# A change to a kernel

A Trainium2 kernel in raw Bass. Each change is traced through the code before it is run; then its result is given, and at the end why.

## The inputs

From the reference program:

~~~python
D_MODEL = 1024
BATCH = 1
SEQ = 256
DEPTH = 2
HEAD_DIM = 64
NSA_HEADS = 6
NSA_KV_GROUPS = 2
NSA_REP = NSA_HEADS // NSA_KV_GROUPS
N_BRANCH = 3
CMP_LEN = 32
CMP_STRIDE = 16
CMP_HIDDEN = 2 * HEAD_DIM
SEL_BLOCK = 64
SEL_TOP_N = 16
WINDOW = 512
NSA_Q_BLOCK = 32
MLA_HEADS = 5
MLA_Q_RANK = 256
MLA_KV_RANK = 128
MLA_NOPE_DIM = 64
MLA_ROPE_DIM = 32
MLA_V_DIM = 64
ATTN_Q_BLOCK = 128
RET_HEADS = 5
RET_CHUNK = 128
ROPE_THETA = 500000.0
PARTIAL_ROPE_DIM = HEAD_DIM // 4
RET_THETA = 10000.0
D_FF = 4 * D_MODEL
NORM_EPS = 1e-6
NEG_INF = -1e30
FORCE_SCORE = 1e9
NSA_Q_W = NSA_HEADS * HEAD_DIM
NSA_KV_W = NSA_KV_GROUPS * HEAD_DIM
NSA_GATE_W = NSA_HEADS * N_BRANCH
MLA_OUT_W = MLA_HEADS * MLA_V_DIM
RET_W = RET_HEADS * HEAD_DIM
MIX_WIDTH = NSA_Q_W + MLA_OUT_W + RET_W
IN_SIZES = (NSA_Q_W, NSA_KV_W, NSA_KV_W, NSA_KV_W, NSA_KV_W, NSA_KV_W, NSA_KV_W, NSA_GATE_W,
            MLA_Q_RANK, MLA_KV_RANK, MLA_ROPE_DIM, RET_W, RET_W, RET_W, RET_W)
CONV_K = 3
def setup_inputs(seed=0):
    out = dict(first_inputs(seed))
    for name, value in second_inputs(seed + 1).items():
        if name != "x":
            out[name + "_2"] = value
    return out
def setup_inputs(seed=0):
    import zlib
    import numpy as np
    out = dict(_drawn_inputs(seed))
    spreads = {}
    factors = {'cmp_pos_k': 8.0,
     'mla_q_norm': 8.0,
     'mla_kv_norm': 8.0,
     'ret_gn_gain': 6.011,
     'pool_scale_2': 3.314,
     'q_norm_w_2': 8.0,
     'k_norm_w_2': 8.0}
    for name, (base, spread) in spreads.items():
        noise = np.random.default_rng([zlib.crc32(name.encode()), seed]).standard_normal(out[name].shape)
        drawn = base * np.exp(spread * noise) if base else spread * noise
        out[name] = __import__('jax').numpy.asarray(drawn.astype(out[name].dtype))
    for name, factor in factors.items():
        out[name] = (out[name] * factor).astype(out[name].dtype)
    return out
~~~

## The kernel

This version passes the check below. Parts that the changes do not touch are left out, as marked.

~~~python
import concourse.bass as bass
from concourse import mybir
from contextlib import ExitStack
import numpy as np
F32 = mybir.dt.float32
I32 = mybir.dt.int32
F32R = mybir.dt.float32r
ALU = mybir.AluOpType
ACT = mybir.ActivationFunctionType
AX = mybir.AxisListType
P = 128
D = 1024
S = 256
TT = S // P
KC = D // P
# ... lines 16 to 24 left out
F1 = D_FF1 // P
# ... lines 26 to 46 left out
def _up_tiles():
    out = []
    for j in range(F1 // 2):
# ... lines 50 to 80 left out
def last_user(tiles, t, half):
    kind, j = tiles[t]
    n = 2 * j + half if isinstance(j, int) else None
# ... lines 84 to 89 left out
    if kind in ("wout", "up", "gate", "mix"):
        return {"wout": "wo", "up": "up", "gate": "g", "mix": "A"}[kind] + str(n)
    if kind == "gu":
        return ("gt", "up")[half] + str(j)
    if kind == "down":
        k = F1 if tiles is TILES1 else F2
        m = 8 * n + 7
        return f"dn{m // k}" + (f".{m % k}" if m % k != k - 1 else "")
    return (kind, j)[half]
def split_units(tiles):
    return [(t, half, last_user(tiles, t, half)) for t, (kind, _) in enumerate(tiles) if kind not in WHOLE
            for half in range(2)]
# ... lines 102 to 106 left out
def down_steps(kf):
    out = []
    for n in range(KC):
        for k in range(kf):
            if (n * kf + k) % 8 == 7 and k < kf - 1:
# ... lines 112 to 131 left out
def order1():
# ... lines 133 to 145 left out
    out += [f"mt{c}" for c in range(KC)] + [f"wo{n}" for n in range(KC)] + ["ss2"]
    out += [f"up{n}" for n in range(F1)]
    return out + down_steps(F1)
# ... lines 149 to 157 left out
def order2():
# ... lines 159 to 171 left out
    out += [f"wo{n}" for n in range(KC)] + ["ss2"]
# ... lines 173 to 205 left out
N_CONST = _place(CONSTS, [("ident", 128), ("rotp", 128), ("rotm", 128), ("rotr", 128), ("half", 128), ("ones", 128),
# ... lines 207 to 214 left out
def constants():
# ... lines 216 to 219 left out
    def rotation(starts, half):
        m = np.zeros((P, P), np.float32)
        for s in starts:
            for i in range(half):
                m[s + half + i, s + i] = -1.0
                m[s + i, s + half + i] = 1.0
# ... lines 226 to 231 left out
    put("half", (i[:, None] // HD == i[None, :] // HD).astype(np.float32))
# ... lines 233 to 244 left out
    e16, e32, e64 = (np.arange(0, d, 2, dtype=np.float32) / np.float32(d) for d in (16, 32, 64))
    power = lambda base, e: np.power(base, e.astype(np.float64)).astype(np.float32)
    one = np.float32(1.0)
    for s in (0, 64):
        inv[s:s + 16, 0] = np.tile(one / power(5e5, e16), 2)
        inv[s:s + 64, 2] = np.tile(one / power(1e4, e64), 2)
        inv[s:s + 16, 3] = np.tile(power(5e5, -e16), 2)
    inv[64:96, 1] = np.tile(one / power(5e5, e32), 2)
    put("inv", inv)
    g = np.log(1.0 - 2.0 ** (-5.0 - np.arange(RET_HEADS)))
    diff = (np.arange(S)[None, :] - i[:, None])[:, None, :]
    put("decay", np.where(diff >= 0, np.exp(np.maximum(diff, 0) * g[None, :, None]), 0.0) * HD ** -0.5)
    win = np.array([[2, 8], [4, 16]])
    w = win[i // HD]
    put("invc", 1.0 / np.minimum(np.arange(S)[None, None, :] + 1, w[:, :, None]))
    return c
def trn_kernel(nc, consts, vec1, vec2, once, pos, xin, stream, out):
    ctx = ExitStack()
    with ctx:
        def sb(name, shape, dt=F32):
            return ctx.enter_context(nc.sbuf_tensor(name, shape, dt))
        def bank(name):
            return ctx.enter_context(nc.psum_tensor(name, [P, 512], F32))
        def sem(name):
            return ctx.enter_context(nc.semaphore(name))
        cst = sb("cst", [P, N_CONST])
        v1all = sb("v1all", [P, LAYERS, N_V1])
        v1 = sb("v1", [P, N_V1])
        v2all = sb("v2all", [P, LAYERS, N_V2])
        v2 = sb("v2", [P, N_V2])
        onc = sb("onc", [P, N_ONCE])
        trig = sb("trig", [P, 2, 4, S])
        ring = sb("ring", [P, RING, TILE])
        x = sb("x", [P, KC, S])
# ... lines 279 to 293 stand in the diff
        ny = sb("ny", [P, 2, S])
        nt2 = sb("nt2", [P, 2, S])
        rstd2 = sb("rstd2", [P, 2, S])
        nt, rstd = nt2[:, 0, :], rstd2[:, 0, :]
        tcs = sb("tcs", [P, 2, S])
        tss = sb("tss", [P, 2, S])
        tc, ts = tcs[:, 0, :], tss[:, 0, :]
        tmp4 = [tcs[:, 0, :], tcs[:, 1, :], tss[:, 0, :], tss[:, 1, :]]
        sq_in = work[:, 0:KC * S].rearrange("p (c s) -> p c s", c=KC)
        sq_h = nc.alloc_sbuf_tensor_at("sq_h", [P, KC, S], F32, offset=h_at)
        cursor = [0]
        def piece(*shape):
            n = 1
            for s_ in shape:
                n *= s_
            a = work[:, cursor[0]:cursor[0] + n]
            cursor[0] += n
            assert cursor[0] <= WORK
            if len(shape) == 2:
                a = a.rearrange("p (a b) -> p a b", a=shape[0])
            elif len(shape) == 3:
                a = a.rearrange("p (a b c) -> p a b c", a=shape[0], b=shape[1])
            return a
        rope1 = piece(11, S)
        tokm = piece(TT, TM1)
        qm = piece(MLA_HEADS, S)
        km = piece(MLA_HEADS, S)
        vm = piece(TT, 320)
        hid = piece(2, 32)
        gel = piece(3, 64)
        kcT = piece(NP16)
        grep = piece(2, 96)
        vbd = piece(384)
        pc = piece(192)
# ... lines 328 to 344 left out
        y1H = rounded("y1H", BIG + 8192, 4)
        y1L = rounded("y1L", BIG + 9216, 4)
        y2H = rounded("y2H", BIG + 0, 4)
        y2L = rounded("y2L", BIG + 1024, 4)
        modall = sb("modall", [P, LAYERS, 48])
        mod = sb("mod", [P, 48])
        mods = sb("mods", [P, 3, KC])
        adac = sb("adac", [P, 48])
        cb2 = onc[:, KC:KC + D]
        sm = sb("sm", [P, 2, 384])
        pr = sb("pr", [P, 2, 384])
        prT = sb("prT", [P, 2, 384])
        latsq3 = pr[:, :, :].rearrange("p a b -> p (a b)").rearrange("p (c s) -> p c s", c=3)
        nmax = sb("nmax", [P, NH1, 2])
        psumv = sb("psumv", [P, NH1, 2])
        coef = sb("coef", [P, NH1, 2])
# ... lines 361 to 378 left out
        def V1(name, i=None):
            at, w = VEC1[name]
            return v1[:, at:at + w] if i is None else v1[:, at + i:at + i + 1]
        def V2(name, i=None):
            at, w = VEC2[name]
            return v2[:, at:at + w] if i is None else v2[:, at + i:at + i + 1]
# ... lines 385 to 390 left out
        x_ready = sem("x_ready")
# ... lines 392 to 490 left out
        def _(sp):
# ... lines 492 to 503 left out
            def rest(tiles, turns, units, lo_base, layer, first):
                for t in range(RING, len(tiles)):
                    wait_free(tiles, turns, units, lo_base, layer, t - RING)
                    load(t % RING, first + t)
            def ahead(tiles, turns, units, lo_base, layer, first):
                n = len(tiles)
                for t in range(n - RING, n):
                    wait_free(tiles, turns, units, lo_base, layer, t)
                    load(t % RING, first + n + t % RING)
# ... lines 513 to 519 left out
                rest(TILES2, A2, SU2, LO2, layer, layer * T2 + LAYERS * T1)
                ahead(TILES2, A2, SU2, LO2, layer, layer * T2 + LAYERS * T1)
            rest(TILES2, A2, SU2, LO2, LAYERS - 1, (LAYERS - 1) * T2 + LAYERS * T1)
            for c in range(0, KC, 2):
                sp.wait_ge(x_ready, X_FINAL + c + 2)
                sp.dma_start(out[:, c:c + 2, :], x[:, c:c + 2, :]).then_inc(stored, 16)
            sp.wait_ge(stored, 16 * KC // 2)
        @block.tensor
        def _(pe):
            for b in range(BANKS):
                pe.sem_inc(acc_drained[b], 1)
            pe.wait_ge(inputs_in, 16 * 5)
            state = {}
            def enter(turns, layer, tiles, visits_base, units, lo_base):
                state.update(turns=turns, layer=layer, next=0, tiles=tiles, visits=visits_base, units=units,
                             lo_base=lo_base, unit=0)
            def open_acc(name):
                tn = state["turns"]
                assert tn.turn[name] == state["next"], name
                state["next"] += 1
                pe.wait_ge(acc_drained[tn.bank(name)], tn.free(name, state["layer"]))
                return acc[tn.bank(name)]
            def tile(kind, j):
                t = state["tiles"].index((kind, j))
                slot = t % RING
                n = len([u for u in range(len(state["tiles"])) if u % RING == slot])
                pe.wait_ge(got[slot], state["layer"] * (16 * n) + 16 * (state["visits"][slot] + t // RING + 1))
                return ring[:, slot, :]
            def next_unit():
                u = state["unit"]
                state["unit"] += 1
                pe.wait_ge(lo_ready, state["layer"] * len(state["units"]) + (state["lo_base"] + u + 1))
                return wH[:, u % SPLIT, :], wL[:, u % SPLIT, :]
            def split_product(out, w, y, first, last):
# ... lines 554 to 559 stand in the diff
                wh, wl = blocks(next_unit())
                a = open_acc(name)
                for c in range(KC):
                    if h_base is not None:
# ... lines 564 to 570 stand in the diff
                for t in range(TT):
                    a = open_acc(f"{kind}{j}{t}")
                    for c in range(KC):
                        wh, wl = (v[:, c % 4, 0:n] for v in parts[c // 4])
                        hh, hl = hH[:, c, t * P:(t + 1) * P], hL[:, c, t * P:(t + 1) * P]
                        last = split_product(a[:, 0:n], (hh, hl), (wh, wl), c == 0, c == KC - 1)
                    last.then_inc(acc_full, 1)
                    if (kind, j, t) == ("tm", 0, 0):
                        rot1("r4")
            def down(kf, ready, base):
                wh = wl = None
                for n in range(KC):
                    a = open_acc(f"dn{n}")
                    for k in range(kf):
                        m = n * kf + k
                        if m % 8 == 0:
# ... lines 587 to 594 stand in the diff
            def sum_squares(name, base):
                sq = sq_in if name == "ss2" else sq_h
                a = open_acc(name)
                for c in range(KC):
                    if c % 2 == 0:
                        pe.wait_ge(sq_ready, base + c // 2 + 1)
                    last = pe.matmul(a[:, 0:S], C("ones"), sq[:, c, :], start=c == 0, stop=c == KC - 1)
                last.then_inc(acc_full, 1)
            def rotate(name, m, src, rows=slice(0, P)):
                a = open_acc("rot_" + name)
                pe.matmul(a[rows, 0:S], m, src, start=True, stop=True).then_inc(acc_full, 1)
            def drained(name):
                tn = state["turns"]
                pe.wait_ge(acc_drained[tn.bank(name)], tn.drained(name, state["layer"]))
            def attention(head, n, base, filler):
                L = state["layer"]
                for i in range(n + 2):
                    if i < n:
                        q, k, _ = head(i)
                        pe.wait_ge(s_drained, L * n + (base + i + 1))
                        b = ps_s[i % 2]
                        pe.matmul(b[:, 0:P], q[:, 0:P], k[:, 0:P], start=True, stop=True)
                        pe.matmul(b[:, P:3 * P], q[:, P:S], k, start=True, stop=True).then_inc(s_full, 1)
                    if 1 <= i <= n:
                        j = i - 1
                        pe.wait_ge(p_ready, L * n + (base + j + 1))
                        pe.wait_ge(pt_copied, L * n + (base + j + 1))
                        for c in range(3):
                            last = pe.transpose(ps_t[:, c * P:(c + 1) * P], pr[:, j % 2, c * P:(c + 1) * P], C("ident"))
                        last.then_inc(pt_full, 1)
                    if i >= 2:
                        j = i - 2
                        _, _, v = head(j)
                        pe.wait_ge(pt_copied, L * n + (base + j + 2))
# ... lines 629 to 637 left out
            hs = lambda c: (hH[:, c, :], hL[:, c, :])
            with pe.Fori(0, LAYERS) as L:
# ... lines 640 to 776 left out
                for n in range(KC):
                    project(f"wo{n}", hs)
                sum_squares("ss2", L * 8 + 4)
                for n in range(F1):
                    project(f"up{n}", hs, KC if n == 0 else None)
                down(F1, a_ready, 0)
            enter(AF, 0, TILES2, VISITS2, SU2, LO2)
            sum_squares("ssf", LAYERS * 8)
            with pe.Fori(0, LAYERS) as L:
                enter(A2, L, TILES2, VISITS2, SU2, LO2)
                sum_squares("ss1", L * 8 + Q2)
                for i, u in enumerate(STEPS2):
# ... lines 789 to 792 left out
                    if i in SQUARES_AT:
# ... lines 794 to 796 left out
                        pe.matmul(a[:, :], C("half"), sq2[:, 2 * b:2 * b + 2, :], start=True, stop=True).then_inc(acc_full, 1)
# ... lines 798 to 823 left out
                for n in range(KC):
                    wh, wl = blocks(next_unit())
                    for name, first, k in (("P", 0, 2), ("C", 2, 2), ("A", 4, 4)):
                        a = open_acc(f"{name}{n}")
                        for c in range(first, first + k):
                            yh, yl = (y1H, y1L) if c < 4 else (y2H, y2L)
                            last = split_product(a[:, 0:S], (wh[:, c, :], wl[:, c, :]), (yh[:, c % 4, :], yl[:, c % 4, :]),
                                                 c == first, c == first + k - 1)
                        last.then_inc(acc_full, 1)
                for n in range(KC):
                    project(f"wo{n}", hs, merged_base=0 if n == 0 else None)
# ... lines 835 to 842 left out
        def _(act):
# ... lines 844 to 853 left out
            act.activation(ada_t, cb2, ACT.Tanh, scale=0.5).then_inc(ctanh, 1)
            own = [0]
            def link(ins):
                own[0] += 1
                ins.then_inc(act_step, 1)
                act.wait_ge(act_step, own[0])
# ... lines 860 to 870 left out
            def round_h(count):
                for c in range(KC):
                    act.wait_ge(h_pre, count + (c + 1))
                    act.activation(hH[:, c, :], tmp4[c % 4], ACT.Copy).then_inc(hh_ready, 1)
            def out_and_norm(first_unit, x_count, tn, L):
                for n in range(KC):
                    feed(first_unit + n + 1 + SPLIT)
                    if n % 2 == 1:
                        act.wait_ge(x_ready, x_count + (n + 1))
# ... lines 880 to 884 left out
            def feed(count):
                tn, L = fed["tn"], fed["L"]
                for u in range(fed["next"], min(count, len(fed["units"]))):
                    t, half, _ = fed["units"][u]
                    slot = t % RING
                    if half == 0:
# ... lines 891 to 894 left out
                    act.activation(wH[:, u % SPLIT, :], ring[:, slot, half * UNIT:(half + 1) * UNIT], ACT.Copy)\
                        .then_inc(hi_ready, 1)
                    fed["next"] = u + 1
            def estimate(tn, name, L, i):
                act.wait_ge(acc_drained[tn.bank(name)], tn.drained(name, L))
                link(act.activation(ny[:, i, :], nv[:, i, :], ACT.Ln))
                act.activation(ny[:, i, :], ny[:, i, :], ACT.Exp, scale=-0.5).then_inc(y_ready, 1)
            def down_squares(steps, x_count):
                release = {name: u for u, (_, _, name) in enumerate(fed["units"]) if name.startswith("dn")}
                for name in steps:
                    if "." not in name and int(name[2:]) % 2 == 1:
                        n = int(name[2:])
                        act.wait_ge(x_ready, x_count + (n + 1))
# ... lines 908 to 922 left out
            with act.Fori(0, LAYERS) as L:
# ... lines 924 to 943 left out
                act.activation(gate, tokm[:, :, GT:GT + 18], ACT.Exp, scale=-1.0).then_inc(gexp, 1)
                def behind(i):
                    if i == 3:
                        act.wait_ge(ge, L * 2 + 1)
                        act.activation(gel[:, 1, 0:60], gel[:, 1, 0:60], ACT.Exp, scale=-2.0 * GELU_C).then_inc(ge, 1)
# ... lines 949 to 951 left out
                    if i == 8:
                        act.activation(rgx_(), tokm[:, :, RG:RG + 320], ACT.Tanh, scale=0.5).then_inc(gexp, 1)
# ... lines 954 to 969 left out
                    if i == 16:
                        act.wait_ge(gn_v, L + 1)
                        link(act.activation(gnst[:, 3, :], gnst[:, 2, :], ACT.Ln))
                        act.activation(gnst[:, 3, :], gnst[:, 3, :], ACT.Exp, scale=-0.5).then_inc(gn_y, 1)
                attention(NH1, 0, L, behind)
                feed(24 + SPLIT // 2)
                for c in range(KC):
                    a = full(A1, f"mt{c}", L)
                    act.activation(hH[:, c, :], a[:, 0:S], ACT.Copy).then_inc(tH_ready, 1)
# ... lines 979 to 981 left out
                for n in range(F1):
                    a = full(A1, f"up{n}", L)
                    if n >= 4:
                        act.wait_ge(a_ready, L * F1 + (n - 3))
# ... lines 986 to 988 left out
                    act.wait_ge(up_squared, L * F1 + (n + 1))
                    act.activation(aH[:, n, :], tmp4[n % 4], ACT.Copy).then_inc(aH_ready, 1)
                    feed(32 + n + 1 + SPLIT)
                down_squares(down_steps(F1), L * (2 * KC) + KC)
                end_layer()
            estimate(AF, "ssf", 0, 0)
            for i in range(4):
                act.wait_ge(x_ready, LAYERS * 2 * KC + 2 * i + 2)
                square_pair(i, sq_h)
            end_layer()
            with act.Fori(0, LAYERS) as L:
# ... lines 1000 to 1006 left out
                for i, u in enumerate(STEPS2):
# ... lines 1008 to 1020 left out
                    if i in SQUARES_AT:
# ... lines 1022 to 1024 left out
                        act.activation(ny[:], ny[:], ACT.Exp, scale=-0.5).then_inc(y_ready, 1)
                for b in range(2):
                    a = full(A2, f"pw{b}", L)
                    act.activation(y1H[:, b, :], a[:, 0:S], ACT.Identity, scale=V2("pscale", b)).then_inc(ypH_ready, 1)
# ... lines 1029 to 1031 left out
                def gates(i):
                    for n in gates_at(i):
                        take(A2, f"g{n}", L, big[:, n, :], func=ACT.Tanh, scale=0.5)
# ... lines 1035 to 1040 left out
                for n in range(KC):
                    feed(44 + n + 1 + SPLIT)
                    act.wait_ge(mg_ready, L * KC + (n + 1))
                    act.activation(hH[:, n, :], merged[:, n % 4, :], ACT.Copy).then_inc(mgH_ready, 1)
                out_and_norm(52, L * (2 * KC) + X2, A2, L)
                round_h(L * (2 * KC) + (H2 + KC))
                for n in range(F2):
# ... lines 1048 to 1050 left out
                    act.activation(r4[n % 4], a[:, 0:S], ACT.Tanh, scale=0.5).then_inc(tanh_ready, 1)
                    feed(60 + 2 * n + 1 + SPLIT)
                    act.wait_ge(aT_ready, L * F2 + (n + 1))
                    act.activation(aH[:, n, :], pair2[n % 2], ACT.Copy).then_inc(a2H_ready, 1)
# ... lines 1055 to 1058 left out
        def _(dve):
            own = [0]
            def link(ins):
                own[0] += 1
                ins.then_inc(dve_step, 1)
                dve.wait_ge(dve_step, own[0])
# ... lines 1065 to 1068 left out
            TTN, TSC, STT = nc.vector.tensor_tensor, nc.vector.tensor_scalar, nc.vector.scalar_tensor_tensor
# ... lines 1070 to 1082 left out
            link(TSC(k, k, magic, None, ALU.add))
            link(TSC(k, k, magic, None, ALU.subtract))
            link(STT(r, k, -c1, ang, ALU.mult, ALU.add))
            link(STT(r, k, -c2, r, ALU.mult, ALU.add))
            link(STT(r, k, -c3, r, ALU.mult, ALU.add))
            lim = 3.1415925
            TSC(trig[:, 1, :, :], r, lim, -lim, ALU.min, ALU.max).then_inc(trig_arg, 1)
            link(STT(k, r, -1.0, r, ALU.mult, ALU.max))
            TSC(trig[:, 0, :, :], k, -1.0, float(np.pi / 2), ALU.mult, ALU.add).then_inc(trig_arg, 1)
            dve.wait_ge(ctanh, 1)
            link(STT(cb2, ada_t, 1.0, cb2, ALU.add, ALU.mult))
# ... lines 1094 to 1098 left out
            def ada(j, half, L):
                slot = TILES1.index(("ada", j)) % RING
                n = len([u for u in range(T1) if u % RING == slot])
                if half == 0:
                    dve.wait_ge(got[slot], L * (16 * n) + 16 * (TILES1.index(("ada", j)) // RING + 1))
                products = ring[:, slot, half * UNIT:(half + 1) * UNIT]
                STT(products, products, 1.0, cb2, ALU.mult, ALU.mult, accum_out=adac[:, 2 * j + half:2 * j + half + 1])\
                    .then_inc(ada_dve, 1)
            fed = {}
            def feed_layer(tiles, units, lo_base, L):
                fed.update(tiles=tiles, units=units, lo_base=lo_base, L=L, next=0)
            def feed(count):
                for u in range(fed["next"], min(count, len(fed["units"]))):
                    t, half, _ = fed["units"][u]
                    dve.wait_ge(hi_ready, fed["L"] * len(fed["units"]) + (fed["lo_base"] + u + 1))
                    TTN(wL[:, u % SPLIT, :], ring[:, t % RING, half * UNIT:(half + 1) * UNIT],
                        wH[:, u % SPLIT, :].bitcast(F32), ALU.subtract).then_inc(lo_ready, 1)
                    fed["next"] = u + 1
                    kind, j = fed["tiles"][min(t + 1, len(fed["tiles"]) - 1)] if half else fed["tiles"][t - 1]
                    if kind == "ada":
                        ada(j, 1 - half, fed["L"])
            def rest_of(dst, src, hi):
                return TTN(dst, src, hi.bitcast(F32), ALU.subtract)
            def norm_out(gain, shift, count):
                for c in range(KC + 1):
                    if c < KC:
                        last = STT(tmp4[c % 4], x[:, c, :], gain(c), rstd, ALU.mult, ALU.mult)
                        if shift is not None:
                            link(last)
                            last = TSC(tmp4[c % 4], tmp4[c % 4], shift(c), None, ALU.add)
                        last.then_inc(h_pre, 1)
                    if c >= 1:
                        dve.wait_ge(hh_ready, count + c)
                        rest_of(hL[:, c - 1, :], tmp4[(c - 1) % 4], hH[:, c - 1, :]).then_inc(h_ready, 1)
            def last_product(steps, units, turns, L, evac):
                release = {name: u for u, (_, _, name) in enumerate(units) if name.startswith("dn")}
                for name in steps:
                    if "." not in name:
# ... lines 1137 to 1142 stand in the diff
            def refine(i, count, v=None, y=None, t=None, dst=None):
                v = nv[:, i, :] if v is None else v
                y = ny[:, i, :] if y is None else y
                t = nt if t is None else t
                dst = rstd if dst is None else dst
                link(TTN(t, y, y, ALU.mult))
                link(STT(t, v, -0.5, t, ALU.mult, ALU.mult))
                link(STT(dst, t, 1.5, y, ALU.add, ALU.mult))
            def rope(tn, name, L, src, tab, outs, signal, rows=slice(0, P)):
                turn_of_rope[0] ^= 1
                tc, ts = tcs[:, turn_of_rope[0], :], tss[:, turn_of_rope[0], :]
                TTN(tc[rows, :], src, trig[rows, 0, tab, :], ALU.mult)
                a = full(tn, "rot_" + name, L)
                TTN(ts[rows, :], a[rows, 0:S], trig[rows, 1, tab, :], ALU.mult)\
                    .then_inc(acc_drained[tn.bank("rot_" + name)], 1)
                dve.wait_ge(acc_drained[tn.bank("rot_" + name)], tn.drained("rot_" + name, L))
                for dst, part in outs:
                    last = TTN(dst, tc[part, :], ts[part, :], ALU.add)
                last.then_inc(signal, 1)
            def scores(i, n, base, L, scale):
                if i >= 2:
                    dve.wait_ge(p_ready, L * n + (base + i - 1))
                dve.wait_ge(s_full, L * n + (base + i + 1))
                STT(sm[:, i % 2, :], ps_s[i % 2][:, 0:384], scale, C("mask"), ALU.mult, ALU.add).then_inc(s_drained, 1)
                dve.wait_ge(s_drained, L * n + (base + i + 3))
                nc.vector.tensor_reduce(nmax[:, i, 0:1], sm[:, i % 2, 0:P], AX.X, ALU.max, negate=True)
                nc.vector.tensor_reduce(nmax[:, i, 1:2], sm[:, i % 2, P:3 * P], AX.X, ALU.max, negate=True)\
                    .then_inc(nmax_ready, 1)
            with dve.Fori(0, LAYERS) as L:
                own[0] = 0
                nc.vector.tensor_copy(v1[:], v1all[:, L, :]).then_inc(vec_ready, 1)
                dve.wait_ge(vec_ready, L + 1)
                feed_layer(TILES1, SU1, 0, L)
                mean_square(A1, "ss1", L, 0, D)
# ... lines 1177 to 1199 left out
                def shifted(src, j):
# ... lines 1201 to 1205 left out
                    for g in range(2):
                        part = fk[j][:, :, g, :]
# ... lines 1208 to 1210 left out
                        TTN(part[:, 0:8, :], a0, pos_[:, 0:8].unsqueeze(2).to_broadcast([P, 8, N_CMP]), ALU.add)
                        last = TTN(part[:, 8:16, :], a1, pos_[:, 8:16].unsqueeze(2).to_broadcast([P, 8, N_CMP]), ALU.add)
# ... lines 1213 to 1224 left out
                for c in range(2):
                    STT(cqn[:, c, :], raw[:, 7 + c, :], V1("qn", c), rstd, ALU.mult, ALU.mult).then_inc(lat_ready, 1)
                dve.wait_ge(y_ready, L * Y1 + 3)
                refine(1, None)
                STT(cqn[:, 2, :], raw[:, 9, :], V1("kvn", 0), rstd, ALU.mult, ALU.mult).then_inc(lat_ready, 1)
# ... lines 1230 to 1235 left out
                link(TSC(gate, gate, 1.0, None, ALU.add))
                nc.vector.reciprocal(gate, gate).then_inc(gate_ready, 1)
                dve.wait_ge(gate_ready, L + 1)
                def output(i):
# ... lines 1240 to 1242 left out
                    if kind != "mla":
                        b = 3 * hh + (1 if kind == "slc" else 2)
                        link(TTN(coef[:, i, :].unsqueeze(2), coef[:, i, :].unsqueeze(2), gate[:, :, b:b + 1], ALU.mult))
                    dve.wait_ge(o_full, L * NH1 + (i + 1))
                    for t in range(TT):
# ... lines 1248 to 1252 left out
                        else:
                            m = mixed[:, t, 64 * hh:64 * hh + 64]
                            last = STT(m, o, coef[:, i, t:t + 1], m, ALU.mult, ALU.add)
                    last.then_inc(o_drained, 1)
                def decay_scores(hh):
# ... lines 1258 to 1261 left out
                    TTN(w[:, 0:S], a[:, 0:S], decay[:, hh, :], ALU.mult)
                    TTN(w[:, S:S + P], a[:, S:S + P], decay[:, hh, 0:P], ALU.mult).then_inc(rw_ready, 1)
# ... lines 1264 to 1269 left out
                def gelu_argument():
# ... lines 1271 to 1273 left out
                    link(TTN(gu, gx, gx, ALU.mult))
                    link(TSC(gu, gu, 0.044715, 1.0, ALU.mult, ALU.add))
                    TTN(gu, gu, gx, ALU.mult).then_inc(ge, 1)
                def gelu():
                    gu, gd = gel[:, 1, 0:60], gel[:, 2, 0:60]
                    dve.wait_ge(ge, L * 2 + 2)
                    link(TSC(gd, gu, 1.0, None, ALU.add))
                    link(nc.vector.reciprocal(gu, gd))
                    link(nc.vector.memset(hid[:, :, :], 0.0))
                    for j in range(2):
                        last = TTN(hid[:, j, :].rearrange("p (g n) -> p g n", g=2)[:, :, 0:N_CMP],
# ... lines 1285 to 1302 left out
                def mask_values():
                    a = full(A1, "vbd", L)
                    TTN(vbd[0:96, :].rearrange("p (h d) -> p h d", h=NSA_HEADS),
# ... lines 1306 to 1311 left out
                def compressed_softmax():
                    split = lambda v: v.rearrange("p (t g n) -> p g t n", t=TT, g=2)
                    for g in range(2):
                        a = full(A1, f"cs{g}", L)
                        STT(split(pc)[:, g, :, :], a[:, 0:96].rearrange("p (t n) -> p t n", t=TT), HD ** -0.5,
                            split(C("cmask"))[:, g, :, :], ALU.mult, ALU.add).then_inc(acc_drained[A1.bank(f"cs{g}")], 1)
                        dve.wait_ge(acc_drained[A1.bank(f"cs{g}")], A1.drained(f"cs{g}", L))
                    link(nc.vector.tensor_reduce(cst12[:, 0, :], pc3, AX.X, ALU.max))
                    TTN(pc3, pc3, bc(cst12[:, 0, :]), ALU.subtract).then_inc(csub, 1)
                def compressed_weights():
                    dve.wait_ge(cexp, L + 1)
                    link(TTN(pc[:], pc[:], C("ckeep"), ALU.mult))
                    link(nc.vector.tensor_reduce(cst12[:, 1, :], pc3, AX.X, ALU.add))
# ... lines 1325 to 1327 left out
                    link(TTN(cst12[:, 2, :].rearrange("p (t h) -> p t h", t=TT),
                             cst12[:, 2, :].rearrange("p (t h) -> p t h", t=TT), g4[:, :, :, 0], ALU.mult))
                    TTN(pc3, pc3, bc(cst12[:, 2, :]), ALU.mult).then_inc(pc_ready, 1)
                def add_compressed():
                    dve.wait_ge(o_drained, L * NH1 + 11)
                    for t in range(TT):
                        a = full(A1, f"co{t}", L)
                        TTN(mixed[:, t, 0:384], a[:, 0:384], mixed[:, t, 0:384], ALU.add)\
# ... lines 1336 to 1357 left out
                def group_norm(i):
                    if i == 14:
                        dve.wait_ge(acc_drained[A1.bank(f"ro{RET_HEADS - 1}")], A1.drained(f"ro{RET_HEADS - 1}", L))
                        link(nc.vector.tensor_reduce(gnst[:, 0, :], o10, AX.X, ALU.add))
                        link(TSC(gnst[:, 1, :], gnst[:, 0, :], 1.0 / HD, None, ALU.mult))
                    if i == 14:
                        link(TTN(o10, o10, bg(gnst[:, 1, :]), ALU.subtract))
                        link(TTN(s10, o10, o10, ALU.mult))
                    if i == 15:
                        link(nc.vector.tensor_reduce(gnst[:, 4, :], s10, AX.X, ALU.add))
                        TSC(gnst[:, 2, :], gnst[:, 4, :], 1.0 / HD, EPS, ALU.mult, ALU.add).then_inc(gn_v, 1)
                    if i == 12:
                        dve.wait_ge(gexp, L * 2 + 2)
                        link(STT(gx_, gx_, 1.0, tokm[:, :, RG:RG + 320], ALU.add, ALU.mult))
                    if i == 13:
                        link(TTN(gx_, gx_, V1("gn").unsqueeze(1).to_broadcast([P, TT, 320]), ALU.mult))
                    if i == 17:
                        dve.wait_ge(gn_y, L + 1)
                        refine(0, None, gnst[:, 2, :], gnst[:, 3, :], gnst[:, 4, :], gnst[:, 5, :])
                        link(TTN(o10, o10, bg(gnst[:, 5, :]), ALU.mult))
                    if i == 17:
                        link(STT(mixed[:, :, 704:1024], ro_all(0).rearrange("p (t f) -> p t f", t=TT), 0.5, gx_,
                                 ALU.mult, ALU.mult))
                for i in range(NH1 + 2):
                    if i < NH1:
                        scores(i, NH1, 0, L, scale1(i))
                    if i >= 2:
                        output(i - 2)
                    others(i)
                    if i == NH1:
                        feed(24 + SPLIT // 2)
                dve.wait_ge(o_drained, L * NH1 + (NH1 + 1))
                dve.sem_inc(mixed_ready, 1)
                for c in range(KC):
                    dve.wait_ge(tH_ready, L * KC + (c + 1))
                    rest_of(hL[:, c, :], psum_of(A1, f"mt{c}")[:, 0:S], hH[:, c, :])\
                        .then_inc(acc_drained[A1.bank(f"mt{c}")], 1)
# ... lines 1395 to 1401 stand in the diff
                mean_square(A1, "ss2", L, 0, D)
                dve.wait_ge(y_ready, L * Y1 + 4)
                refine(0, None)
                norm_out(lambda c: V1("ln2", c), None, L * (2 * KC) + KC)
                for n in range(F1):
                    dve.wait_ge(aH_ready, L * F1 + (n + 1))
                    rest_of(aL[:, n, :], tmp4[n % 4], aH[:, n, :]).then_inc(a_ready, 1)
# ... lines 1409 to 1415 stand in the diff
                dve.wait_ge(ada_dve, L * (2 * N_ADA) + 2 * N_ADA)
                nc.vector.tensor_copy(modall[:, L, :], adac[:])
                end_layer()
            mean_square(AF, "ssf", 0, 0, D)
            dve.wait_ge(y_ready, YF + 1)
            refine(0, None)
            for c in range(KC):
                STT(x[:, c, :], x[:, c, :], onc[:, c:c + 1], rstd, ALU.mult, ALU.mult).then_inc(x_ready, 1)
            dve.wait_ge(x_ready, X2)
            end_layer()
            with dve.Fori(0, LAYERS) as L:
                own[0] = 0
                nc.vector.tensor_copy(v2[:], v2all[:, L, :]).then_inc(vec_ready, 1)
                dve.wait_ge(vec_ready, L + (LAYERS + 1))
                feed_layer(TILES2, SU2, LO2, L)
                nc.vector.memset(up_[:, :, 0:16], 0.0)
                nc.vector.memset(sw[:, :, 0:16], 0.0)
                nc.vector.memset(cv[:, :, 0:2], 0.0).then_inc(pad_ready, 1)
                link(STT(mod[:], modall[:, L, :], 0.5, V2("bada"), ALU.mult, ALU.add))
                link(STT(mods[:, 0, :], mod[:, 8:16], 1.0, V2("n1"), ALU.add, ALU.mult))
                link(STT(mods[:, 1, :], mod[:, 32:40], 1.0, V2("n2"), ALU.add, ALU.mult))
                link(TSC(mods[:, 2, :], mod[:, 16:24], 0.5, None, ALU.mult))
                mean_square(A2, "ss1", L, 0, D)
                feed(2)
                dve.wait_ge(y_ready, L * Y2N + (Y2 + 1))
                refine(0, None)
                norm_out(lambda c: mods[:, 0, c:c + 1], lambda c: mod[:, c:c + 1], L * (2 * KC) + H2)
                feed(SPLIT)
                pair = lambda v: v.unsqueeze(1).to_broadcast([P, 2, S])
                for i, u in enumerate(STEPS2):
                    if i in SQUARES_AT:
                        name = f"ssp{SQUARES_AT[i]}"
                        a = full(A2, name, L)
                        TSC(nv[:], a[:, :].rearrange("p (a s) -> p a s", s=S), 1.0 / HD, EPS, ALU.mult, ALU.add)\
                            .then_inc(acc_drained[A2.bank(name)], 1)
                    if i in REFINE_AT:
# ... lines 1452 to 1454 left out
                        STT(qk2[:, 2 * b:2 * b + 2, :], raw[:, 2 * b:2 * b + 2, :], V2("qn" if b < 2 else "kn", 0), rstd2[:],
                            ALU.mult, ALU.mult).then_inc(qn2_ready, 1)
                    if i in ROTATE_AT:
# ... lines 1458 to 1461 left out
                        TTN(tcs[:], qk2[:, 2 * b:2 * b + 2, :], pair(trig[:, 0, 3, :]), ALU.mult)
                        name = f"rotp{b}"
                        a = full(A2, name, L)
                        TTN(tss[:], a[:, :].rearrange("p (a s) -> p a s", s=S), pair(trig[:, 1, 3, :]), ALU.mult)\
                            .then_inc(acc_drained[A2.bank(name)], 1)
                        dve.wait_ge(acc_drained[A2.bank(name)], A2.drained(name, L))
                        TTN(qk2[:, 2 * b:2 * b + 2, :], tcs[:], tss[:], ALU.add).then_inc(qk2_ready, 1)
                    if u[:2] == "cc":
# ... lines 1470 to 1474 left out
                        TTN(cv[:, b, 2:2 + S], a[:, 0:S], cu[:, b, :], ALU.mult).then_inc(acc_drained[A2.bank(u)], 1)
                        dve.wait_ge(acc_drained[A2.bank(u)], A2.drained(u, L))
                        link(TSC(tc, cv[:, b, 2:2 + S], V2("conv", 4 + b), None, ALU.mult))
                        link(STT(tc, cv[:, b, 1:1 + S], V2("conv", 2 + b), tc, ALU.mult, ALU.add))
                        link(STT(tc, cv[:, b, 0:S], V2("conv", b), tc, ALU.mult, ALU.add))
                        TTN(yc[:, b, :], tc, cb[:, b, :], ALU.mult).then_inc(ycf_ready, 1)
                    feed(units_before(i + 1) + SPLIT)
                for b in range(2):
                    dve.wait_ge(ypH_ready, L * 2 + (b + 1))
                    STT(y1L[:, b, :], psum_of(A2, f"pw{b}")[:, 0:S], V2("pscale", b), y1H[:, b, :].bitcast(F32),
# ... lines 1485 to 1491 left out
                    dve.wait_ge(o_full, L * NH2 + (LAYERS * NH1 + i + 1))
                    for t in range(TT):
                        last = TSC(ya[:, t, 64 * i:64 * i + 64], ps_o[:, 64 * t:64 * t + 64], coef[:, i, t:t + 1], None, ALU.mult)
                    last.then_inc(o_drained, 1)
                def gates(i):
                    for n in gates_at(i):
                        feed(20 + n + 1 + SPLIT)
                for i in range(NH2 + 2):
                    if i < NH2:
                        scores(i, NH2, LAYERS * NH1, L, HD ** -0.5)
                    if i >= 1:
                        gates(i - 1)
                    if i >= 2:
                        output(i - 2)
                dve.wait_ge(o_drained, L * NH2 + (LAYERS * NH1 + NH2 + 1))
                dve.sem_inc(ya_ready, 1)
                gates(NH2 + 1)
                for c in range(4):
                    dve.wait_ge(tH_ready, L * 4 + (M2 + c + 1))
                    rest_of(y2L[:, c, :], psum_of(A2, f"yt{c}")[:, 0:S], y2H[:, c, :])\
                        .then_inc(acc_drained[A2.bank(f"yt{c}")], 1)
                for n in range(KC + 2):
                    if n < KC:
                        if n >= 2:
                            dve.wait_ge(mg_ready, L * KC + (n - 1))
                        if n >= 4:
                            dve.wait_ge(merged_ready, L * KC + (n - 3))
                        for m, name in enumerate(MIXERS):
                            a = full(A2, f"{name}{n}", L)
                            STT(product(n, m), big[:, KC * m + n, :], 1.0, a[:, 0:S], ALU.add, ALU.mult)\
                                .then_inc(acc_drained[A2.bank(f"{name}{n}")], 1)
                        feed(44 + n + 1 + SPLIT)
                    if n >= 2:
                        dve.wait_ge(mgH_ready, L * KC + (n - 1))
# ... lines 1526 to 1532 stand in the diff
                mean_square(A2, "ss2", L, 0, D)
                dve.wait_ge(y_ready, L * Y2N + (Y2 + 6))
                refine(0, None)
                norm_out(lambda c: mods[:, 1, c:c + 1], lambda c: mod[:, 24 + c:25 + c], L * (2 * KC) + (H2 + KC))
                for n in range(F2):
                    dve.wait_ge(tanh_ready, L * F2 + (n + 1))
                    g = psum_of(A2, f"gt{n}")
                    STT(tmp4[n % 4], r4[n % 4], 1.0, g[:, 0:S], ALU.add, ALU.mult)\
                        .then_inc(acc_drained[A2.bank(f"gt{n}")], 1)
                    feed(60 + 2 * n + 1 + SPLIT)
                    dve.wait_ge(acc_drained[A2.bank(f"gt{n}")], A2.drained(f"gt{n}", L))
                    u = full(A2, f"up{n}", L)
                    STT(pair2[n % 2], tmp4[n % 4], 0.5, u[:, 0:S], ALU.mult, ALU.mult).then_inc(aT_ready, 1)
                    dve.wait_ge(aT_ready, L * F2 + (n + 1))
                    dve.sem_inc(acc_drained[A2.bank(f"up{n}")], 1)
                    feed(60 + 2 * n + 2 + SPLIT)
                    dve.wait_ge(a2H_ready, L * F2 + (n + 1))
# ... lines 1550 to 1556 stand in the diff
                end_layer()
        @block.gpsimd
        def _(pool):
            own = [0]
            def link(ins):
                own[0] += 1
                ins.then_inc(pool_step, 1)
                pool.wait_ge(pool_step, own[0])
            TTN = nc.gpsimd.tensor_tensor
            with pool.Fori(0, LAYERS) as L:
                own[0] = 0
                pool.wait_ge(pad_ready, L + 1)
                w0 = 16
                for b, u in enumerate(("pa", "pb")):
                    pool.wait_ge(acc_drained[A2.bank(u)], A2.drained(u, L))
                    for j in range(2 if b == 0 else 4):
                        src, dst = (up_[:, b, :] if j == 0 else sw[:, (j - 1) % 2 * 2 + 1, :]), sw[:, j % 2 * 2 + 1, :]
                        link(TTN(dst[:, w0:w0 + S], src[:, w0:w0 + S], src[:, w0 - 2 ** j:w0 - 2 ** j + S], ALU.add))
                    lo, hi = sw[:, 1, :], sw[:, 3, :]
                    res = sw[:, 2 * b, w0:w0 + S]
                    TTN(res[0:64, :], lo[0:64, w0:w0 + S], invc[0:64, b, :], ALU.mult)
                    link(TTN(res[64:128, :], hi[64:128, w0:w0 + S], invc[64:128, b, :], ALU.mult))
                    link(TTN(res, res, up_[:, b, w0:w0 + S], ALU.subtract))
                    pool.sem_inc(pooled, 1)
                for n in range(KC):
                    name = f"{MIXERS[-1]}{n}"
                    pool.wait_ge(acc_drained[A2.bank(name)], A2.drained(name, L))
                    mg = product(n, 0)
                    link(TTN(mg, mg, product(n, 1), ALU.add))
                    TTN(mg, mg, product(n, 2), ALU.add).then_inc(mg_ready, 1)
                pool.sem_clear(pool_step)
def _blocks(w):
    k, n = w.shape
    b = np.zeros((P, k // P, P), np.float32)
# ... lines 1591 to 1708 left out
~~~

## The check

Each version is built for the chip and then run in the instruction-level simulator with its race detector on. The run must end, and the outputs must be finite and agree with the reference within bounds. A version can fail by a data race, a semaphore race, a deadlock, NaN or inf, wrong values, a read of memory that it has not written, or a refusal by the build. The simulator fills memory that was never written with NaN and refuses most reads of bytes that still belong to an earlier tile.

## Change 1, to the kernel above

~~~diff
--- before.py
+++ after.py
@@ -279,15 +279,16 @@
         wH = sb("wH", [P, SPLIT, UNIT], F32R)
         wL = sb("wL", [P, SPLIT, UNIT], F32R)
         h_at = nc.sbuf_base
-        hH = sb("hH", [P, KC, S], F32R)
-        hL = sb("hL", [P, KC, S], F32R)
+        hHL = sb("hHL", [P, 2, KC, S], F32R)
+        hH, hL = hHL[:, 0, :, :], hHL[:, 1, :, :]
         BIG = 24 * S
         WORK = F1 * S * 2 - BIG
         region_at = nc.sbuf_base
         region = sb("region", [P, F1 * S * 2])
         def rounded(name, at, k):
             return nc.alloc_sbuf_tensor_at(name, [P, k, S], F32R, offset=region_at + 4 * at)
-        aH, aL = rounded("aH", 0, F1), rounded("aL", F1 * S, F1)
+        aHL = nc.alloc_sbuf_tensor_at("aHL", [P, 2, F1, S], F32R, offset=region_at)
+        aH, aL = aHL[:, 0, :, :], aHL[:, 1, :, :]
         big = region[:, 0:BIG].rearrange("p (c s) -> p c s", s=S)
         work = region[:, BIG:BIG + WORK]
         nv = sb("nv", [P, 2, S])
@@ -554,6 +555,9 @@
                 pe.matmul(out, w[0], y[0], start=first, stop=False)
                 pe.matmul(out, w[0], y[1], start=False, stop=False)
                 return pe.matmul(out, w[1], y[0], start=False, stop=last)
+            def wide_product(out, w, both, first, last):
+                pe.matmul(out[:, :], w[0], both, start=first, stop=False)
+                return pe.matmul(out[:, 0:S], w[1], both[:, 0, :], start=False, stop=last)
             def blocks(parts):
                 return [v.rearrange("p (c n) -> p c n", n=P) for v in parts]
             def project(name, y, h_base=None, merged_base=None):
@@ -564,7 +568,11 @@
                         pe.wait_ge(h_ready, state["layer"] * (2 * KC) + (h_base + c + 1))
                     if merged_base is not None:
                         pe.wait_ge(merged_ready, state["layer"] * KC + (merged_base + c + 1))
-                    last = split_product(a[:, 0:S], (wh[:, c, :], wl[:, c, :]), y(c), c == 0, c == KC - 1)
+                    w = (wh[:, c, :], wl[:, c, :])
+                    if name[:2] == "wo":
+                        last = wide_product(a, w, hHL[:, :, c, :], c == 0, c == KC - 1)
+                    else:
+                        last = split_product(a[:, 0:S], w, y(c), c == 0, c == KC - 1)
                 last.then_inc(acc_full, 1)
             def project_tokens(kind, j, n):
                 parts = [[v.rearrange("p (c n) -> p c n", n=256) for v in next_unit()] for _ in range(2)]
@@ -587,8 +595,7 @@
                             wh, wl = blocks(next_unit())
                         if n == 0:
                             pe.wait_ge(ready, state["layer"] * kf + (base + k + 1))
-                        last = split_product(a[:, 0:S], (wh[:, m % 8, :], wl[:, m % 8, :]), (aH[:, k, :], aL[:, k, :]),
-                                             k == 0, k == kf - 1)
+                        last = wide_product(a, (wh[:, m % 8, :], wl[:, m % 8, :]), aHL[:, :, k, :], k == 0, k == kf - 1)
                         if m % 8 == 7 and k < kf - 1:
                             last.then_inc(acc_full, 1)
                     last.then_inc(acc_full, 1)
@@ -1137,6 +1144,16 @@
                         evac(int(name[2:]))
                     if name in release:
                         feed(release[name] + 1 + SPLIT)
+            def add_halves(a, scale, n):
+                for part in range(2):
+                    half = a[:, part * S:(part + 1) * S]
+                    if scale is None:
+                        last = TTN(x[:, n, :], half, x[:, n, :], ALU.add)
+                    else:
+                        last = STT(x[:, n, :], half, scale, x[:, n, :], ALU.mult, ALU.add)
+                    if part == 0:
+                        link(last)
+                return last
             def mean_square(tn, name, L, i, n):
                 a = full(tn, name, L)
                 TSC(nv[:, i, :], a[:, 0:S], 1.0 / n, EPS, ALU.mult, ALU.add).then_inc(acc_drained[tn.bank(name)], 1)
@@ -1395,7 +1412,7 @@
                 feed(24 + SPLIT)
                 for n in range(KC):
                     a = full(A1, f"wo{n}", L)
-                    TTN(x[:, n, :], a[:, 0:S], x[:, n, :], ALU.add).then_inc(x_ready, 1)
+                    add_halves(a, None, n).then_inc(x_ready, 1)
                     dve.wait_ge(x_ready, L * (2 * KC) + (n + 1))
                     dve.sem_inc(acc_drained[A1.bank(f"wo{n}")], 1)
                     feed(24 + n + 1 + SPLIT)
@@ -1409,7 +1426,7 @@
                     feed(32 + n + 1 + SPLIT)
                 def evac(n):
                     a = full(A1, f"dn{n}", L)
-                    TTN(x[:, n, :], a[:, 0:S], x[:, n, :], ALU.add).then_inc(x_ready, 1)
+                    add_halves(a, None, n).then_inc(x_ready, 1)
                     dve.wait_ge(x_ready, L * (2 * KC) + (KC + n + 1))
                     dve.sem_inc(acc_drained[A1.bank(f"dn{n}")], 1)
                 last_product(down_steps(F1), SU1, A1, L, evac)
@@ -1526,7 +1543,7 @@
                         rest_of(hL[:, n - 2, :], merged[:, (n - 2) % 4, :], hH[:, n - 2, :]).then_inc(merged_ready, 1)
                 for n in range(KC):
                     a = full(A2, f"wo{n}", L)
-                    STT(x[:, n, :], a[:, 0:S], mods[:, 2, n:n + 1], x[:, n, :], ALU.mult, ALU.add).then_inc(x_ready, 1)
+                    add_halves(a, mods[:, 2, n:n + 1], n).then_inc(x_ready, 1)
                     dve.wait_ge(x_ready, L * (2 * KC) + (X2 + n + 1))
                     dve.sem_inc(acc_drained[A2.bank(f"wo{n}")], 1)
                     feed(52 + n + 1 + SPLIT)
@@ -1550,7 +1567,7 @@
                     rest_of(aL[:, n, :], pair2[n % 2], aH[:, n, :]).then_inc(a2_ready, 1)
                 def evac(n):
                     a = full(A2, f"dn{n}", L)
-                    STT(x[:, n, :], a[:, 0:S], mod[:, 40 + n:41 + n], x[:, n, :], ALU.mult, ALU.add).then_inc(x_ready, 1)
+                    add_halves(a, mod[:, 40 + n:41 + n], n).then_inc(x_ready, 1)
                     dve.wait_ge(x_ready, L * (2 * KC) + (X2 + KC + n + 1))
                     dve.sem_inc(acc_drained[A2.bank(f"dn{n}")], 1)
                 last_product(down_steps(F2), SU2, A2, L, evac)
~~~

### Trace

1. The diff, hunk by hunk.
- Hunk 1: `hH`, `hL` become views of one tensor `hHL` [P, 2, KC, S] F32R. `aH`, `aL` become views of `aHL` [P, 2, F1, S] at `region_at`.
- Hunk 2: new `wide_product`: one matmul into `out[:, :]` (512 columns) and one into `out[:, 0:S]`.
- Hunk 3: `project` uses it for names starting "wo", reading `hHL[:, :, c, :]`.
- Hunk 4: `down` uses it, reading `aHL[:, :, k, :]`.
- Hunk 5: new `add_halves` on VectorE: two adds into `x[:, n, :]`, with `link` on `dve_step` between them.
- Hunks 6 to 9: the four evacuations (`wo`, `dn` in A1 and in A2) call it; `x_ready` and `acc_drained` lines stay.

2. Layout of `hHL`. KC·S = 2048 elements, 8192 bytes per half, 16384 in all, as before. `h_at` is read just before the allocation, so `sq_h` [P, KC, S] still covers the first 8192 bytes, which is `hHL[:, 0]`, the hi half. No growth in SBUF.

3. Layout of `aHL`. D_FF = 4096 suggests F1 = 32; the line for `D_FF1` is left out. Old `aL` began at `region_at + 4·F1·S`. Index 1 of `aHL` begins F1·S elements in, the same byte. Total 2·F1·S elements, equal to `region`. In the second stage `down(F2, ...)` reads `aHL[:, :, k, :]` for k < F2; writers are `act.activation(aH[:, n, :], pair2[n % 2], ...)` and `rest_of(aL[:, n, :], ...)`, both views of `aHL`. Writer and reader agree on name and bytes.

4. Does one tensor in place of two widen any access? `aHL[:, :, k, :]` is the pattern [partition][step F1·S, 2][1, 256]: exactly `aH[k]` and `aL[k]`. With F1 = 32 the step is 8192 elements. The Trainium skill, SBUF — State Buffer, says a step of 32768 overflows the 16-bit field; 8192 and 2048 (for `hHL`) fit, and both steps stay inside the partition row. The bytes read equal those `split_product` read.

5. Operand legality of the wide matmul. Moving operand [128, 2, 256] is 512 elements; output `a[:, :]` is [128, 512] fp32. `bank` allocates [P, 512] F32, 2 KiB, one bank. The Trainium skill, TensorE: Matmul & The Clock Gate, gives 128×512 as the moving maximum for all dtypes, so 512 sits on the limit and not over it. Both operands are F32R, as in the old three matmuls. A 3-D moving operand with a flat output already stands in `pe.matmul(a[:, :], C("half"), sq2[:, 2 * b:2 * b + 2, :], ...)`; that one is contiguous and not shown to be F32R, so it does not settle the strided F32R case. The size rule clears only its size here.

6. Arithmetic and written-bits. c = 0: the wide matmul with `start=True` clears the bank's bits and writes columns 0..255 = wh·hi, 256..511 = wh·lo, setting all 512. The narrow one, `start=False`, adds wl·hi on 0..255. c = 3: both add. c = 7: the wide adds with `stop=False`, the narrow adds with `stop=True`. Left half holds Σ(wh·hi + wl·hi), right half Σ wh·lo; their sum is the three old terms. Only one `start=True` per group, so no bits are cleared in mid-group.

7. Does the missing stop on columns 256..511 matter? The Trainium skill, PSUM — Partial Sum Buffer, states that `last_mm` has no observable effect, that a synchronised read within a group is allowed, and that matmuls start and complete in program order. So `last.then_inc(acc_full, 1)` on the narrow matmul fires after the wide one has finished, and the right half is complete when `full(...)` passes. The next `open_acc` of that bank starts with its own `start=True`.

8. Is the right half of an `acc` bank free for `wo` and `dn`? `open_acc` waits on `acc_drained[tn.bank(name)]` and returns the whole bank. Earlier users of columns above 256, `co`, `rotp` and `ssp` among them, release through the same semaphore. The new reader of the right half must end before release: the part-1 add carries `.then_inc(x_ready, 1)`, then `dve.wait_ge(x_ready, ... + n + 1)`, then `sem_inc(acc_drained)`. Part 0 was complete earlier through `link`. Release follows both reads.

9. Waits before the wide matmul reads lo. Formerly the first matmul read hi and the second lo, both behind the same wait. In `down`, `pe.wait_ge(ready, layer·kf + base + k + 1)` for n = 0: `a_ready` is incremented by the `rest_of(aL...)` write, itself behind `aH_ready`; k = 0 needs 1, k = 31 needs 32 in layer 0. For A2 `wo0`, `merged_ready` comes from `rest_of(hL...)`. For A1 `wo`, `project(f"wo{n}", hs)` has no such wait; `hL[c]` is signalled on `acc_drained[mt c]`, and any `drained` call before it lies in left-out lines. No wait was placed between the old first and second matmul, so whatever ordered lo for the second also precedes the first. The weight release: the last matmul of each step still reads `w[1]` and carries the `acc_full` increments at `m % 8 == 7` and at the end; counts unchanged.

10. The added `link`. `own[0] = 0` opens each `Fori` body; `link` raises the Python counter, increments `dve_step` and waits at once for that value. A1 gains 8 + 8 links per layer, A2 the same. Each wait value is absolute within the layer, so the semaphore must return to zero at `end_layer()`, whose lines are left out; the pool block shows the pattern `pool.sem_clear(pool_step)`. If the VectorE reset is a clear or uses `own[0]`, the extra 16 are covered; a fixed constant would not be, and nothing printed shows one. Increment and wait are adjacent, so only one increment can meet each wait. The last link of a layer is waited on before the later `x_ready` wait.

11. Hazards on `x[:, n, :]`. Part 0 reads and writes it, part 1 reads the result: `link(last)` orders them. `x_ready` rises once per n, on part 1: layer 0 `wo` gives 1..8, `dn` 9..16, matching the waits. ScalarE squares wait on `x_ready`, so they never see the half-added value. Part 0 writes `x` at the same place in the stream as the old add, behind `full`, so earlier readers of `x` are ordered as before.

12. VectorE operands. Each add has one PSUM input (`half`), one SBUF input and, in A2, a [P, 1] fp32 pointer scalar. Scaled form: x + s·left + s·right = x + s·(left + right). The rounding differs at fp32 level only. While VectorE reads the bank, TensorE is held off it by `acc_drained`, and no printed ScalarE line reads a `wo` or `dn` bank.

13. Weighing. No fault follows from the printed lines. The riskiest new access is the 512-wide strided F32R matmul and the VectorE read of columns 256..511; the read is closed by `last.then_inc(acc_full, 1)` before it and `dve.wait_ge(x_ready, ...)` before release. Remaining risks: a refusal of the wide F32R operand or of the region left without a stop, then the unseen reset of `dve_step`. The version is expected to pass.

Verdict before the run: it passes the check (chance of passing: 80 in 100).

### Result

The version passed the check. It also gave the right result on a Trainium2 chip.

## Why change 1 passed

A near version read memory that it had not written, or went out of bounds:

~~~text
RuntimeError: Attempt to read data for sbuf tensor hHL_52 (id: 23) accessed memory that's potentially conflicting with
  - hH (line 265, 
~~~

From that version to this one:

~~~diff
--- before.py
+++ after.py
@@ -280,6 +280,6 @@
         wL = sb("wL", [P, SPLIT, UNIT], F32R)
         h_at = nc.sbuf_base
-        hH = sb("hH", [P, KC, S], F32R)
-        hL = sb("hL", [P, KC, S], F32R)
+        hHL = sb("hHL", [P, 2, KC, S], F32R)
+        hH, hL = hHL[:, 0, :, :], hHL[:, 1, :, :]
         BIG = 24 * S
         WORK = F1 * S * 2 - BIG
@@ -288,7 +288,6 @@
         def rounded(name, at, k):
             return nc.alloc_sbuf_tensor_at(name, [P, k, S], F32R, offset=region_at + 4 * at)
-        aH, aL = rounded("aH", 0, F1), rounded("aL", F1 * S, F1)
         aHL = nc.alloc_sbuf_tensor_at("aHL", [P, 2, F1, S], F32R, offset=region_at)
-        hHL = nc.alloc_sbuf_tensor_at("hHL", [P, 2, KC, S], F32R, offset=h_at)
+        aH, aL = aHL[:, 0, :, :], aHL[:, 1, :, :]
         big = region[:, 0:BIG].rearrange("p (c s) -> p c s", s=S)
         work = region[:, BIG:BIG + WORK]
~~~

The change holds because the old names are views of the joined tensors, not tensors of their own. `hH, hL = hHL[:, 0, :, :], hHL[:, 1, :, :]` makes every write of `hH` and `hL` a write of `hHL`. The wide matmul's read of `hHL[:, :, c, :]` therefore meets bytes last written under its own name. `aH, aL = aHL[:, 0, :, :], aHL[:, 1, :, :]` does the same for `down`.

The near version kept `hH` and `hL` as tensors of their own and laid `hHL` over them with `alloc_sbuf_tensor_at(..., offset=h_at)`. The writers filled `hH`, the matmul read `hHL`, and the message names that pair: a read of `hHL_52` conflicting with `hH`. The deciding rule comes from the check and the message: most reads are refused while the bytes belong to another tensor. `aHL` over `aH` and `aL` likely had the same fault; the run stopped earlier, so that is not run.

The alias `sq_h` over the hi half survives in the passing code. `sum_squares` reads it under that name, and `hH` is written again before each `wo` product.

In the near version the addresses and the printed waits were the same, so the chip would likely have read the right bytes (not run).

Columns 256..511 are released only after `dve.wait_ge(x_ready, ...)`, which follows both adds.

The trace in hindsight. Steps 1 and 3 decided it: they showed that `hH`, `hL`, `aH` and `aL` are views, so writer and reader share name and bytes. The explicit name check was made for `aHL`; for `hHL` it followed from steps 1 and 2. 

Step 3 took F1 = 32 from `D_FF`, its line being left out, and steps 4 and 9 used that value. Step 9 (the order of `hL` before A1 `wo`) and step 10 (the reset of `dve_step`) rested on left-out lines. The pass and the chip run settle the 512-wide strided F32R operand and the columns left without a stop. The pass with the race detector settles the 16 extra links per layer.

To carry over. When two SBUF tensors are joined so that one instruction reads both halves, check that the old names become views of the joined tensor. If a second allocation over the same offset leaves the writers on the old name, the simulator refuses most reads through the new one.
